# A change to a kernel

A Trainium2 kernel in Tile. Each change is traced through the code before it is run; then its result is given, and at the end why.

## The inputs

From the reference program:

~~~python
D_MODEL = 1024
BATCH = 1
SEQ = 512
DEPTH = 1
N_META = 16
BLOCK = 128
PAD_FRONT = BLOCK - N_META
HEAD_DIM = 64
FOX_HEADS = 8
SWA_Q_HEADS = 8
SWA_KV_HEADS = 2
WINDOW = 128
N_BUCKETS = 32
MAX_DISTANCE = 128
D_FF = 2816
EPS = 1e-6
NEG = -1e30
FORGET_BIAS_INIT = 2.0
FOX_W = FOX_HEADS * HEAD_DIM
SWA_QW = SWA_Q_HEADS * HEAD_DIM
SWA_KVW = SWA_KV_HEADS * HEAD_DIM
D_IN = 3 * FOX_W + FOX_HEADS + SWA_QW + 2 * SWA_KVW + 2 * D_MODEL
kernel_name = "hybrid_fox_swa_sink_macaron_meta"
_drawn_inputs = setup_inputs
def setup_inputs(seed: int = 0) -> dict:
    key = jax.random.key(seed)
    ks = jax.random.split(key, 24)
    f32 = jnp.float32
    def nrm(k, shape, scale):
        return jax.random.normal(k, shape, f32) * scale
    def gain(k, shape):
        return 1.0 + 0.1 * jax.random.normal(k, shape, f32)
    return {
        "x": nrm(ks[0], (BATCH, SEQ, D_MODEL), 1.0),
        "meta_tokens": nrm(ks[1], (N_META, D_MODEL), 1.0),
        "rel_bias_table": nrm(ks[2], (N_BUCKETS, SWA_Q_HEADS), 0.5),
        "ffn1_norm": gain(ks[3], (DEPTH, D_MODEL)),
        "ffn1_w_in": nrm(ks[4], (DEPTH, D_MODEL, 2 * D_FF), D_MODEL ** -0.5),
        "ffn1_w_out": nrm(ks[5], (DEPTH, D_FF, D_MODEL), D_FF ** -0.5),
        "mix_norm": gain(ks[6], (DEPTH, D_MODEL)),
        "w_in": nrm(ks[7], (DEPTH, D_MODEL, D_IN), D_MODEL ** -0.5),
        "forget_bias": FORGET_BIAS_INIT + 0.1 * jax.random.normal(ks[8], (DEPTH, FOX_HEADS), f32),
        "fox_q_norm": gain(ks[9], (DEPTH, HEAD_DIM)),
        "fox_k_norm": gain(ks[10], (DEPTH, HEAD_DIM)),
        "swa_q_norm": gain(ks[11], (DEPTH, HEAD_DIM)),
        "swa_k_norm": gain(ks[12], (DEPTH, HEAD_DIM)),
        "swa_sinks": nrm(ks[13], (DEPTH, SWA_Q_HEADS), 0.5),
        "w_branch_fox": nrm(ks[14], (DEPTH, FOX_W, D_MODEL), FOX_W ** -0.5),
        "w_branch_swa": nrm(ks[15], (DEPTH, SWA_QW, D_MODEL), SWA_QW ** -0.5),
        "w_out": nrm(ks[16], (DEPTH, D_MODEL, D_MODEL), D_MODEL ** -0.5),
        "ffn2_norm": gain(ks[17], (DEPTH, D_MODEL)),
        "ffn2_w_in": nrm(ks[18], (DEPTH, D_MODEL, 2 * D_FF), D_MODEL ** -0.5),
        "ffn2_w_out": nrm(ks[19], (DEPTH, D_FF, D_MODEL), D_FF ** -0.5),
    }
def setup_inputs(seed=0):
    import zlib
    import numpy as np
    out = dict(_drawn_inputs(seed))
    spreads = {}
    factors = {'forget_bias': 19.471,
     'fox_q_norm': 3.08,
     'fox_k_norm': 3.084,
     'swa_q_norm': 6.697,
     'swa_k_norm': 7.414,
     'swa_sinks': 8.0}
    for name, (base, spread) in spreads.items():
        noise = np.random.default_rng([zlib.crc32(name.encode()), seed]).standard_normal(out[name].shape)
        drawn = base * np.exp(spread * noise) if base else spread * noise
        out[name] = __import__('jax').numpy.asarray(drawn.astype(out[name].dtype))
    for name, factor in factors.items():
        out[name] = (out[name] * factor).astype(out[name].dtype)
    return out
~~~

## The kernel

This version passes the check below. Parts that the changes do not touch are left out, as marked.

~~~python
import math
from contextlib import ExitStack
import numpy as np
import concourse.bass as bass
import concourse.tile as tile
from concourse import mybir
from concourse.masks import make_identity
from concourse._compat import with_exitstack
F32 = mybir.dt.float32
F32R = mybir.dt.float32r
BF16 = mybir.dt.bfloat16
AF = mybir.ActivationFunctionType
ALU = mybir.AluOpType
AX = mybir.AxisListType
PSUM = bass.MemoryType.PSUM
DRAM = bass.MemoryType.DRAM
P = 128
D = 1024
KD = D // P
S = 512
M = 16
T = M + S
NB = S // P
DFF = 2816
NJ = DFF // 256
EPS = 1e-6
NEG = -1e30
HD = 64
PW = 4 * 264
LAG = 3
KG = [(0, 4), (4, 4), (8, 3)]
NU = DFF // P
NC = (4, 3)
TH = T // 2
def bc(ap, pos, n):
    dims = [list(d) for d in ap.ap]
    dims.insert(pos, [0, n])
    return bass.AP(tensor=ap.tensor, offset=ap.offset, ap=dims)
def rows(ap, n):
    return bass.AP(tensor=ap.tensor, offset=ap.offset, ap=[[0, n]] + [list(d) for d in ap.ap])
def weave(main, fill):
    done, out = 0, []
    for i, f in enumerate(main):
        out.append(f)
        upto = (i + 1) * len(fill) // len(main)
        out += fill[done:upto]
        done = upto
    return out
def nothing():
    pass
def run(steps):
    for f in steps:
        f()
@with_exitstack
def kernel_body(
    ctx: ExitStack,
    tc: tile.TileContext,
    x: bass.AP,
# ... lines 59 to 75 left out
):
    nc = tc.nc
    V, A, G, PE, SP = nc.vector, nc.scalar, nc.gpsimd, nc.tensor, nc.sync
    cp = ctx.enter_context(tc.tile_pool(name="const", bufs=1))
    wp = ctx.enter_context(tc.tile_pool(name="wts", bufs=3))
    xp = ctx.enter_context(tc.tile_pool(name="xs", bufs=8))
    dp = ctx.enter_context(tc.tile_pool(name="scr", bufs=1, space=DRAM))
    pp = ctx.enter_context(tc.tile_pool(name="ps", bufs=8, space=PSUM))
    nid = [0]
    def nm(s):
        nid[0] += 1
        return f"{s}_{nid[0]}"
    def psum():
        return pp.tile([P, 512], F32, tag="ps", name=nm("ps"))
    def hi(o, i, scale=None):
        if scale is None:
            return A.copy(o, i)
        return A.activation(o, i, AF.Identity, scale=scale)
    def lo(o, i, h, scale=None, eng=V):
        h = h.bitcast(F32)
        if scale is None:
            return eng.tensor_tensor(out=o, in0=i, in1=h, op=ALU.subtract)
        else:
            return V.scalar_tensor_tensor(out=o, in0=i, scalar=scale, in1=h, op0=ALU.mult, op1=ALU.subtract)
    pieces = []
    def ffn_pieces(wi, wo, token_major):
        nc_ = NC[token_major]
        for gi, (j0, n) in enumerate(KG):
            for u in range(2 * j0, 2 * (j0 + n)):
                if u < nc_:
# ... lines 106 to 108 left out
            if token_major:
                for mq in range(2):
                    for k in range(2 * j0, 2 * (j0 + n), 2):
                        pieces.append(("w", [(wo[mq][:, k : k + 2, :], 2, 512)]))
            else:
                for m in range(KD):
                    pieces.append(("w", [(wo[m][:, 2 * j0 : 2 * (j0 + n), :], 2 * n, 128)]))
    ffn_pieces(w1i, w1o, False)
    pool_from = len(pieces) + 8
    for c in (4, 2, 0, 5, 3, 1, 8, 6, 7):
        for k in (0, 4):
            pieces.append(("w", [(wm[c][:, k : k + 4, :], 4, 256)]))
            if c == 4:
                pieces[-1][1].append((wfa[:, k : k + 4, :], 4, 8))
    for m in range(KD):
        pieces.append(("w", [(wg[m], 8, 128)]))
    pool_to = len(pieces)
    for c in range(4):
        pieces += [("w", [(wg[KD + 2 * c + m], 8, 128)]) for m in range(2)]
        pieces += [("w", [(wbr[b, c], 4, 256)]) for b in range(2)]
    for hf in range(2):
        for m in range(KD):
            pieces.append(("w", [(wout[m], 8, 128)]))
    ffn_pieces(w2i, w2o, True)
    raws, split = {}, {}
    state = {"use": 0, "load": 0, "split": 0}
    shared = {}
    def load(*parts):
        raw = wp.tile([P, PW], F32, tag="raw", name=nm("raw"))
        for c0, ap in parts:
            SP.dma_start(raw[:, c0 : c0 + 128 * ap.shape[1]], ap)
        return raw
    def sums(g, u, gate, up):
        tb_, tc_ = (
            shared["tp"].tile([P, shared["w"]], F32, tag=t, name=nm(t), bufs=2)[:, :1024].rearrange("p (a c) -> p a c", c=512)
            for t in ("tb", "tc")
        )
        SP.dma_start(tb_[:, 0], gate[:, :4])
        SP.dma_start(tb_[:, 1], up[:, :4])
        G.dma_start(tb_.rearrange("p a c -> p (a c)"), up, accum_op=ALU.add)
        def rest():
            b21, b22 = g[:, 512:1024], u[:, 512:1024]
            V.tensor_tensor(out=tc_[:, 0], in0=tb_[:, 0], in1=b22, op=ALU.add)
            V.tensor_tensor(out=tc_[:, 1], in0=tc_[:, 0], in1=b21, op=ALU.add)
            return tc_.rearrange("p a c -> p (a c)"), 8, 128
        return tb_, rest
    def load_to(n):
        while state["load"] < min(n, len(pieces)):
# ... lines 157 to 159 left out
            if kind == "w":
# ... lines 161 to 163 left out
                raw = wp.tile([P, PW], F32, tag="raw", name=nm("raw"))
# ... lines 165 to 173 left out
            elif kind == "B":
                g = shared["g"]
                u = load((512, what[0][:, 4:]))
                tb_, rest = sums(g, u, shared["gate"], what[0])
                raws[c] = (tb_.rearrange("p a c -> p (a c)"), 8, 128)
                raws[c + 1] = rest
                raws[c + 2] = (u[:, 512:1024], 4, 128)
    def split_to(n):
        while state["split"] < min(n, len(pieces)):
            c = state["split"]
            load_to(c + 1)
            state["split"] += 1
            raw = raws.pop(c)
            if callable(raw):
                with tc.issue_after(shared["lo"]):
                    raw = raw()
            raw, nk, w = raw
            wh = wp.tile([P, PW], F32R, tag="wh", name=nm("wh"))
            wl = wp.tile([P, PW], F32R, tag="wl", name=nm("wl"))
            cut = nk * w // (1 if c else 2)
            for a in range(0, nk * w, cut):
                b = slice(a, a + cut)
                hi(wh[:, b], raw[:, b])
                i = lo(wl[:, b], raw[:, b], wh[:, b], eng=G if pool_from <= c < pool_to else V)
                shared["lo"] = getattr(i, "ins", i)
            split[c] = tuple(t[:, : nk * w].rearrange("p (k c) -> p k c", c=w) for t in (wh, wl))
    def piece():
        c = state["use"]
        state["use"] += 1
        split_to(c + 3)
        load_to(c + 5)
        return split.pop(c)
    def prod(outs, sH, sL, first, last, more=False):
        more = {"skip_group_check": True} if more else {}
        for ps, mH, mL in outs:
            PE.matmul(ps, sH, mH, start=first, stop=False, **more)
            PE.matmul(ps, sH, mL, start=False, stop=False, **more)
        for ps, mH, mL in outs:
            PE.matmul(ps, sL, mH, start=False, stop=last, **more)
    h1d = dp.tile([P, KD, S], F32, name="h1d")
    st1 = ExitStack()
    fp = st1.enter_context(tc.tile_pool(name="ffn1", bufs=1))
    hT = fp.tile([P, KD, T], F32, name="hT")
    stL = ExitStack()
    ip = stL.enter_context(tc.tile_pool(name="load", bufs=1))
    xt = [ip.tile([P, D], F32, name=f"xt{i}") for i in range(NB + 1)]
    gT = cp.tile([P, 3, KD], F32, name="gT")
    nhalf = cp.tile([P, 8], F32, name="nhalf")
    V.memset(nhalf, -0.5)
    warm = cp.tile([P, 8], F32, name="warm")
    A.dma_start(gT, gains)
    A.activation(warm, nhalf, AF.Silu)
    SP.dma_start(xt[1], x[0:P])
# ... lines 227 to 232 left out
    tb = ip.tile([P, 32], F32, name="tb32")
    oh = ip.tile([P, 512], F32, name="oh")
# ... lines 235 to 238 left out
    ident = cp.tile([P, P], F32, name="ident")
# ... lines 240 to 243 left out
    ones = cp.tile([P, 2], F32, name="ones")
    V.memset(ones, 1.0)
    sqacc = cp.tile([P, T], F32, name="sqacc")
    gmT, g2T = gT[:, 1], gT[:, 2]
    def rsq(o, i):
        G.tensor_tensor(out=o, in0=i, in1=nhalf[: i.shape[0], : i.shape[1]], op=ALU.pow)
    def tok_cols(i):
        return (0, M) if i == 0 else (M + P * (i - 1), P)
# ... lines 252 to 254 left out
    def spread(r, tiles, dst):
        for group in (tiles[:-4], tiles[-4:]):
            if not group:
                continue
            ps = psum()
            c = 0
            for j, _, n in group:
                PE.matmul(ps[:, c : c + n], bc(r[:n, j], 1, P), ident[:n, :n], start=True, stop=True)
                c += n
            V.tensor_copy(dst[:, group[0][1] : group[0][1] + c], ps[:, :c])
    class Blocks:
        def __init__(self, tiles):
            self.tiles = tiles
        def __getitem__(self, at):
            k = at[1]
            return self.tiles[k // 2][(at[0], k % 2) + tuple(at[2:])]
    def x_tile():
        return xp.tile([P, 2 * T], F32R, tag="x", name=nm("x"))
    def x_blocks(w):
        return Blocks([x_tile()[:, : 2 * w].rearrange("p (k c) -> p k c", c=w) for _ in range(KD // 2)])
    class Halves:
        def __init__(self, pool, xn, th):
            self.pool, self.xn, self.th, self.n = pool, xn, th, 0
            self.x = {}
        def of(self, tok, feat):
            return self.xn[:, 4 * feat : 4 * feat + 4, self.th * tok : self.th * (tok + 1)]
        def tile(self):
            self.n += 1
            t = x_tile() if self.n <= 8 else self.pool.tile([P, 4 * self.th], F32R, name=nm("x"), bufs=1)
            return t[:, : 4 * self.th].rearrange("p (k c) -> p k c", c=self.th)
        def parts(self, name, src):
            h, l = self.x[name] = self.tile(), self.tile()
            hi(h, src)
            lo(l, src, h)
        def part(self, name, src, k):
            if name not in self.x:
                self.x[name] = self.tile(), self.tile()
            h, l = self.x[name]
            return hi(h[:, k], src), lo(l[:, k], src, h[:, k])
        def diff(self, tag, a, b, op=ALU.subtract):
            t = shared["tp"].tile([P, shared["w"]], F32, tag=tag, name=nm(tag), bufs=2)
            t = t[:, : 4 * self.th].rearrange("p (k c) -> p k c", c=self.th)
            V.tensor_tensor(out=t, in0=a, in1=b, op=op)
            return t
        def sums(self):
            s = {}
            def s3():
                self.parts("S3", self.diff("tb", self.of(0, 0), self.of(1, 0)))
            def s1():
                s[1] = self.diff("tc", self.of(1, 0), self.of(1, 1))
                self.parts("S1", s[1])
            def s2():
                s[2] = self.diff("tb", s[1], self.of(0, 0))
                self.parts("S2", s[2])
            def s4():
                self.parts("S4", self.diff("tc", self.of(0, 1), s[2], ALU.add))
            return [s3, s1, s2, s4]
    class Units:
        def __init__(self, pool, X):
            self.pool, self.X, self.th = pool, X, X.th
        def new(self, tag, bufs, w=1):
            return self.pool.tile([P, w * self.th], F32, tag=tag, name=nm(tag), bufs=bufs)
        def product(self, ps, name, w, half, more=False, first=True, last=True):
            h, l = self.X.x[name]
            for k in range(4):
                prod(
                    [(ps[:, : self.th], h[:, k], l[:, k])],
                    w[0][:, 4 * half + k],
                    w[1][:, 4 * half + k],
                    k == 0 and first and not more,
                    k == 3 and last,
                    more,
                )
        def plain(self, dst, mixed):
            th, w, box = self.th, {}, {}
            names = (("A11", "A12"), ("A21", "A22"))
            def part(t, gu, half):
                if t == 0 and half == 0:
                    w[gu] = piece()
                    if gu == 0:
                        box["o"] = self.new("u", 2, 2)
                if half == 0:
                    box["ps", gu] = psum()
                ps = box["ps", gu]
                self.product(ps, names[t][half], w[gu], half, first=half == 0, last=half == 1)
                if half == 0:
                    return
                if gu == 0:
                    box[t] = self.new("s2", 2)
                    A.activation(box[t], ps[:, :th], AF.Silu)
                else:
                    o = box["o"]
                    V.tensor_tensor(out=o[:, th * t : th * t + th], in0=ps[:, :th], in1=box[t], op=ALU.mult)
                    if t:
                        aH, aL = dst()
                        hi(aH, o)
                        lo(aL, o, aH)
            turns = [(0, 0), (1, 0), (0, 1), (1, 1)] if mixed else [(0, 0), (0, 1), (1, 0), (1, 1)]
            return [lambda gu=gu, h=h: part(0, gu, h) for gu, h in turns] + [
                lambda gu=gu, h=h: part(1, gu, h) for gu in range(2) for h in range(2)
            ]
        def unit(self, aH, aL):
            th = self.th
            tt = lambda o, a, b, op: V.tensor_tensor(out=o, in0=a, in1=b, op=op)
            u2 = self.new("u2", 1)
            w = piece()
            b, a = psum(), psum()
            self.product(b, "A11", w, 0)
            p1 = self.new("p1", 2)
            A.copy(p1, b[:, :th])
            self.product(a, "A12", w, 1)
            g = self.new("g", 2)
            tt(g, a[:, :th], p1, ALU.add)
# ... lines 368 to 375 left out
            o = self.new("u", 2, 2)
            tt(o[:, th:], d[:, :th], p7, ALU.subtract)
            w = piece()
            self.product(b, "S2", w, 0, True)
            A.copy(u2, b[:, :th])
            self.product(c, "A22", w, 1, True)
            tt(o[:, th:], o[:, th:], u2, ALU.subtract)
            g = self.new("g", 2)
            tt(g, c[:, :th], u2, ALU.add)
            s2 = self.new("s2", 2)
            A.activation(s2, g, AF.Silu)
            w = piece()
            self.product(d, "S4", w, 0, True)
            tt(o[:, th:], o[:, th:], s2, ALU.mult)
            tt(o[:, :th], d[:, :th], u2, ALU.subtract)
            tt(o[:, :th], o[:, :th], s1, ALU.mult)
            hi(aH, o)
            lo(aL, o, aH)
    shared["tp"], shared["w"] = fp, 4 * TH
    xn = hT
    rin = cp.tile([P, NB + 1], F32, name="rin")
    V.memset(rin, 1.0)
    def entry_rms(tiles, eng):
        for i in tiles:
            n = ttile[i][1]
            sq = ip.tile([P, D], F32, tag="sq0", name=nm("sq0"), bufs=2)
            if eng[i] is A:
                A.activation(sq[:n], xt[i][:n], AF.Square, accum_out=rin[:n, i : i + 1])
                continue
            V.tensor_tensor_reduce(
                out=sq[:n],
                in0=xt[i][:n],
                in1=xt[i][:n],
                scale=1.0,
                scalar=0.0,
                op0=ALU.mult,
                op1=ALU.add,
                accum_out=rin[:n, i : i + 1],
            )
        c = slice(min(tiles), max(tiles) + 1)
        V.tensor_scalar(rin[:, c], rin[:, c], 1.0 / D, EPS, op0=ALU.mult, op1=ALU.add)
        rsq(rin[:, c], rin[:, c])
    def entry_scale(i, eng):
        n = ttile[i][1]
        if eng is A:
            A.activation(xt[i][:n], xt[i][:n], AF.Identity, scale=rin[:n, i : i + 1])
        else:
            V.tensor_scalar(xt[i][:n], xt[i][:n], rin[:n, i : i + 1], None, op0=ALU.mult)
    def to_features(hf, ks):
        c0, w = ehs[hf]
        pss = [psum() for _ in ks]
        for i in (1, 0, 2) if hf == 0 else (3, 4):
            c, n = ttile[i]
            for ps, k in zip(pss, ks):
                PE.transpose(ps[:, c - c0 : c - c0 + n], xt[i][:n, k * P : k * P + P], ident[:n, :n])
        return pss
    def enter_first():
        w = ehs[0][1]
        entry_rms((0, 1), {0: A, 1: V})
        entry_rms((2,), {2: V})
        entry_scale(1, A)
        entry_scale(0, V)
        entry_scale(2, V)
        split_to(1)
        pss = to_features(0, range(6))
        for k in range(KD):
            if k == 2:
                pss += to_features(0, (6, 7))
            if k == 4:
                with ExitStack() as st:
                    for i in last:
                        st.enter_context(tc.issue_after(getattr(i, "ins", i)))
                    split_to(2)
                    entry_rms((3, 4), {3: A, 4: A})
                    split_to(3)
                    for i in (3, 4):
                        entry_scale(i, V)
            g, ps = gT[:, 0, k : k + 1], pss[k][:, :w]
            if k % 2:
                A.activation(xn[:, k, :w], ps, AF.Identity, scale=g)
            else:
                V.tensor_scalar(xn[:, k, :w], ps, g, None, op0=ALU.mult)
            last = X.part(("A11", "A12")[k // 4], X.of(0, k // 4)[:, k % 4], k % 4)
    def enter_second(ks):
        c0, w = ehs[1]
        for k, ps in zip(ks, to_features(1, ks)):
            g = gT[:, 0, k : k + 1]
            A.activation(xn[:, k, c0 : c0 + w], ps[:, :w], AF.Identity, scale=g)
    vecd = dp.tile([8, 512], F32, name="vecd")
    biasd = dp.tile([8, P, 512], F32, name="biasd")
    def position_bias():
        ps = psum()
        PE.matmul(ps[:32], tb, oh, start=True, stop=True)
        vec = fp.tile([32, 512], F32, name="vec")
        V.tensor_copy(vec, ps[:32])
        A.dma_start(vecd, vec[:8])
    def bias_rows():
        SP.dma_start(biasd, bc(vecd, 1, P))
    xm = cp.tile([P, KD, P], F32R, tag="xm", name="xm")
    X = Halves(fp, xn, TH)
    ff1 = Units(fp, X)
    G.memset(xm.bitcast(F32), 0.0)
    enter_first()
    def early(X, ff, dsts, second, sums, more):
        u = [ff.plain(d, i == 0) for i, d in enumerate(dsts)]
        run(weave(u[0][:4] + u[1][:2], second))
        run(weave(u[0][4:] + [s for v in ([u[1][2:]] + u[2:]) for s in v], sums + more))
    def residual(i):
        c, n = ttile[i]
        xr = shared["acts"].tile([P, D], F32, tag="xr", name=nm("xr"), bufs=1)
        A.dma_start(xr[:n], x[P * (i - 1) : P * i] if i else meta)
        return lambda: turn(xr, c, n)
    def turn(xr, c, n):
        for k0 in (0, 4):
            ps = psum()
            for k in range(4):
                PE.transpose(ps[:, k * n : k * n + n], xr[:n, (k0 + k) * P : (k0 + k + 1) * P], ident[:n, :n])
            A.copy(hT[:, k0 : k0 + 4, c : c + n], ps[:, : 4 * n].rearrange("p (k c) -> p k c", c=n))
    got = {}
    def act(pool, w, u):
        j = u // 2
        if j not in got:
            got[j] = tuple(pool().tile([P, 2, w], F32R, tag=t, name=nm(t), bufs=4) for t in ("aH", "aL"))
        return got[j][0][:, u % 2], got[j][1][:, u % 2]
    def loaded():
        position_bias()
        stL.close()
        shared["acts"] = st1.enter_context(tc.tile_pool(name="acts", bufs=2))
    act1 = lambda u: act(lambda: shared["acts"], T, u)
    second = [
        nothing,
        lambda: enter_second(range(4)),
        lambda: enter_second(range(4, KD)),
        loaded,
        lambda: X.parts("A21", X.of(1, 0)),
        lambda: X.parts("A22", X.of(1, 1)),
    ]
    early(X, ff1, [lambda u=u: act1(u) for u in range(NC[0])], second, X.sums(), [nothing])
    for gi, (j0, n) in enumerate(KG):
        for u in range(max(2 * j0, NC[0]), 2 * (j0 + n)):
            later = [residual(i) for i in ((1,), (2,), (3, 0), (4,))[u - 4]] if u < 8 else []
            ff1.unit(*act1(u))
            run(later)
        acts = [got.pop(j) for j in range(j0, j0 + n)]
        if gi == 1:
            bias_rows()
        lastg = gi == len(KG) - 1
        if lastg:
            xH, xL = x_blocks(T), x_blocks(T)
        nk = 2 * n
        for m in range(KD):
            wH, wL = piece()
            pss = [psum() for _ in hs]
            for k in range(nk):
                aH, aL = acts[k // 2]
                prod(
                    [(p[:, :w], aH[:, k % 2, c0 : c0 + w], aL[:, k % 2, c0 : c0 + w]) for p, (c0, w) in zip(pss, hs)],
                    wH[:, k],
                    wL[:, k],
                    k == 0,
                    k == nk - 1,
                )
            for p, (c0, w) in zip(pss, hs):
                hv = hT[:, m, c0 : c0 + w]
                V.scalar_tensor_tensor(out=hv, in0=p[:, :w], scalar=0.5, in1=hv, op0=ALU.mult, op1=ALU.add)
            if lastg:
                hi(xH[:, m], hT[:, m], gmT[:, m : m + 1])
                lo(xL[:, m], hT[:, m], xH[:, m], gmT[:, m : m + 1])
                if m == 0:
                    A.activation(sqacc, hT[:, m], AF.Square)
                else:
                    sq = ff1.new("u", 2, 2)
                    A.activation(sq, hT[:, m], AF.Square)
                    V.tensor_tensor(out=sqacc, in0=sqacc, in1=sq, op=ALU.add)
                A.dma_start(h1d[:, m], hT[:, m, M:])
                G.tensor_copy(xm[:, m, 0:M], xH[:, m, :M].bitcast(F32))
                xm_last = G.tensor_copy(xm[:, m, 32 : 32 + M], xL[:, m, :M].bitcast(F32))
                xm_last = getattr(xm_last, "ins", xm_last)
    bm0 = cp.tile([P, 8, M], F32, name="bm0")
    def skew(e0, n, h0, nh):
        return bass.AP(
            tensor=biasd.tensor, offset=biasd.offset + h0 * P * 512 + e0, ap=[[511, P], [P * 512, nh], [1, n]]
        )
    identb = cp.tile([P, P], BF16, name="identb")
    V.tensor_copy(identb, ident)
    cmask = cp.tile([P, P], BF16, name="cmask")
    G.memset(cmask, 0.0)
    G.affine_select(cmask, cmask, pattern=[[-1, P]], compare_op=ALU.is_ge, fill=NEG, base=0, channel_multiplier=1)
    gq = cp.tile([P, 4], F32, name="gq")
    fb = cp.tile([P, 8], F32, name="fb")
    snk = cp.tile([P, 8], F32, name="snk")
    nsnk = cp.tile([P, 8], F32, name="nsnk")
    with tc.issue_after(xm_last):
        G.dma_start(bm0, skew(368, M, 0, 8))
        G.dma_start(gq, gqk)
        G.dma_start(fb, rows(fbias, P))
        G.dma_start(snk, rows(sinks, P))
    V.tensor_scalar(nsnk, snk, -1.0, None, op0=ALU.mult)
    st1.close()
    def tok_rms(tiles, r):
        ps = psum()
        nt = len(tiles)
        for j, c0 in enumerate(tiles):
            PE.matmul(ps[:, 2 * j : 2 * j + 2], sqacc[:, c0 : c0 + P], ones, start=True, stop=True)
        pv = ps[:, : 2 * nt].rearrange("p (t c) -> p t c", c=2)[:, :, 0]
        V.tensor_scalar(r, pv, 1.0 / D, EPS, op0=ALU.mult, op1=ALU.add)
        rsq(r, r)
    kp = ctx.enter_context(tc.tile_pool(name="keep", bufs=1))
    oA = kp.tile([P, 2, 4, S], F32, tag="o", name="oA")
    zA = kp.tile([P, KD, S], F32, tag="z", name="zA")
    stM = ExitStack()
    mp = stM.enter_context(tc.tile_pool(name="mix", bufs=2))
    r1 = cp.tile([P, NB + 1], F32, name="r1")
    r1sq = cp.tile([P, NB + 1], F32, name="r1sq")
    rb1 = cp.tile([P, S], F32, name="rb1")
    zf = cp.tile([P, NB + 1, 8], F32, name="zf")
    lf = cp.tile([P, 4, 8 * (NB + 1)], F32, name="lf")
    cbd = dp.tile([8, T], F32, name="cbd")
    def mix_rms():
        tok_rms([c0 for c0, _ in ttile], r1)
        V.tensor_tensor(out=r1sq, in0=r1, in1=r1, op=ALU.mult)
        V.tensor_scalar(r1sq, r1sq, 1.0 / HD, None, op0=ALU.mult)
    def tok_step(ps, i, w, k, width):
        c0, _ = ttile[i]
# ... lines 600 to 611 left out
    def tok_result(ps, i, width):
        if i:
            return ps[:, :width]
        t = new("hsq", [P, 264], F32, 3)
        A.copy(t[:M, :width], ps[32 : 32 + M, :width])
        V.tensor_tensor(out=t[:M, :width], in0=ps[:M, :width], in1=t[:M, :width], op=ALU.add)
        return t[:M, :width]
    def tok_chunk(alloc, tiles, evac, finish=None):
        w, box = [], {}
        def one(i, half):
            if not w:
                alloc()
                w.extend([piece(), piece()])
            if half == 0:
                box[i] = psum()
            for k in range(4 * half, 4 * half + 4):
                tok_step(box[i], i, w, k, 256)
            if half:
                box[i] = evac(i, tok_result(box[i], i, 256))
                if i - 1 in box and box[i - 1] is not None:
                    box[i - 1]()
        def end():
            if box[tiles[-1]] is not None:
                box[tiles[-1]]()
            finish()
        st = [lambda i=i, h=h: one(i, h) for i in tiles for h in range(2)]
        if finish is not None:
            st.append(end)
        return st
    def head_norm(ps, i, nh, raw, outs):
        n = M if i == 0 else P
        sq = new("hsq", [P, 264], F32, 3)
        ss = mp.tile([P, 8], F32, tag="hss", name=nm("hss"), bufs=4)
        src = ps[:n, : nh * HD].rearrange("p (h d) -> p h d", d=HD)
        A.activation(sq[:n, : nh * HD], ps[:n, : nh * HD], AF.Square)
        A.activation(raw, src, AF.Identity, scale=r1[:n, i : i + 1])
        V.tensor_reduce(
            out=ss[:n, :nh], in_=sq[:n, : nh * HD].rearrange("p (h d) -> p h d", d=HD), axis=AX.X, op=ALU.add
        )
        V.tensor_scalar(ss[:n, :nh], ss[:n, :nh], r1sq[:n, i : i + 1], EPS, op0=ALU.mult, op1=ALU.add)
        rsq(ss[:n, :nh], ss[:n, :nh])
        def scale():
            for o in outs:
                V.tensor_tensor(out=o, in0=raw, in1=bc(ss[:n, :nh], 2, HD), op=ALU.mult)
        return scale
    def new(tag, shape, dt=F32R, bufs=2):
        return mp.tile(shape, dt, tag=tag, name=nm(tag), bufs=bufs)
    def v_evac(v, i, src):
        n = M if i == 0 else P
        d = v[:n, i].rearrange("p (h r d) -> p h r d", r=2, d=HD)
        src = src.rearrange("p (h d) -> p h d", d=HD)
        hi(d[:, :, 0], src, r1[:n, i : i + 1])
        lo(d[:, :, 1], src, d[:, :, 0], r1[:n, i : i + 1])
    def both_halves(o, rows_, ps):
        other = slice(64 - rows_.start, 128 - rows_.start)
        tmp = new("hsq", [P, 264], F32, 3)[rows_, :256]
        if len(ps.shape) > 2:
            tmp = tmp.rearrange("p (a q) -> p a q", q=P)
        A.copy(tmp, ps[other])
        V.tensor_tensor(out=o, in0=ps[rows_], in1=tmp, op=ALU.add)
    def v_chunk(box):
        def alloc():
            box["v"] = new("v", [P, NB + 1, 512])
        return tok_chunk(alloc, range(NB + 1), lambda i, ps: v_evac(box["v"], i, ps))
    def qk_chunk(box, tag, tiles, gcol):
        off = M if tag == "q" else 0
        qn = {}
        parts = [(1, 2, 3, 4)] if off else [(0, 1, 2), (3, 4)]
        def alloc():
            if off:
                q = new("qH", [P, 4, S])
                box[tag] = q[:, :2], q[:, 2:]
            else:
                box[tag] = tuple(new(tag + x, [P, 2, 4 * P + 3 * M]) for x in "HL")
        def evac(i, ps):
            n = M if i == 0 else P
            qn[i] = new("qn", [P, 4, HD], F32, 6)
            return head_norm(ps, i, 4, qn[i][:n], [qn[i][:n]])
        def finish():
            g = gq[:, gcol : gcol + 1]
            dH, dL = box[tag]
            for pr in range(2):
                for part in parts:
                    ps = psum()
                    c = 0
                    for i in part:
                        n = ttile[i][1]
                        src = qn[i][:n, 2 * pr : 2 * pr + 2].rearrange("p h d -> p (h d)")
                        PE.transpose(ps[:, c : c + n], src, ident[:n, :n])
                        c += n
                    d0 = ttile[part[0]][0] - off
                    d = (slice(None), pr, slice(d0, d0 + c))
                    hi(dH[d], ps[:, :c], g)
                    lo(dL[d], ps[:, :c], dH[d], g)
        return tok_chunk(alloc, tiles, evac, finish)
    def log_forget():
        z = zf.rearrange("p t h -> p (t h)")
        a, e, u, l = (lf[:, j] for j in range(4))
        V.scalar_tensor_tensor(out=a, in0=z, scalar=-1.0, in1=z, op0=ALU.mult, op1=ALU.max)
        A.activation(e, a, AF.Exp, scale=-1.0)
        V.tensor_scalar(u, e, 1.0, None, op0=ALU.add)
        A.activation(l, u, AF.Ln)
        V.tensor_scalar(a, u, -1.0, None, op0=ALU.add)
        V.tensor_tensor(out=e, in0=e, in1=a, op=ALU.subtract)
        V.reciprocal(u, u)
        V.tensor_tensor(out=e, in0=e, in1=u, op=ALU.mult)
        V.tensor_tensor(out=l, in0=l, in1=e, op=ALU.add)
        V.scalar_tensor_tensor(out=l, in0=z, scalar=0.0, in1=l, op0=ALU.min, op1=ALU.subtract)
    def forget_sums():
# ... lines 721 to 728 left out
        V.tensor_copy(lt[:, M:], ps1[:8, :])
        V.tensor_tensor_scan(out=ct, data0=one, data1=lt, initial=0.0, op0=ALU.mult, op1=ALU.add)
        V.tensor_scalar(ct, ct, -8.0, None, op0=ALU.mult)
        A.dma_start(cbd, ct)
    def normalise(t, n, nmx, scol):
        l = new("l", [P, 2], F32, 8)
        A.activation(t, t, AF.Exp, bias=nmx, scale=-1.0, accum_out=l[:, 0:1])
        if scol is not None:
            A.activation(l[:, 1:2], nmx, AF.Exp, bias=scol)
            V.tensor_tensor(out=l[:, 0:1], in0=l[:, 0:1], in1=l[:, 1:2], op=ALU.add)
        V.reciprocal(l[:, 0:1], l[:, 0:1])
        V.tensor_scalar(t, t, l[:, 0:1], None, op0=ALU.mult)
    cbs = {}
    def load_cb(p):
        cbs[p] = new("cb", [P, 2, 544], F32)
        A.dma_start(cbs[p][:, :, :T], rows(cbd[2 * p : 2 * p + 2], P))
    def fox_unit(box, h, ip, before):
# ... lines 746 to 750 left out
        def scores():
            before()
            q, k, cb = box["q"], box["k"], cbs[h // 2]
            for i in (2 * ip, 2 * ip + 1):
# ... lines 755 to 758 left out
                init = 3.0e38
                for pi, (c0, w) in enumerate(spans):
                    ps = psum()
                    sq = (hb, hp // 2, slice(P * i, P * i + P))
                    sk = (hb, hp // 2, slice(c0, c0 + w))
                    last = pi == len(spans) - 1
                    prod([(ps[:, :w], k[0][sk], k[1][sk])], q[0][sq], q[1][sq], True, not last)
                    if last:
                        d0 = M + P * i - c0
                        PE.matmul(ps[:, d0 : d0 + P], identb, cmask, start=False, stop=True)
                    wv = min(w, nk - c0)
                    V.tensor_tensor_reduce(
                        out=t[:, c0 : c0 + wv],
                        in0=ps[:, :wv],
                        in1=cb[:, hh, c0 : c0 + wv],
                        scale=-0.125,
                        scalar=init,
                        op0=ALU.add,
# ... lines 777 to 779 left out
                    init = nmx[:, pi : pi + 1]
                normalise(t[:, :nk], nk, init, None)
                ts_.append(t)
        def turn():
            for gr in [list(range(j, min(j + 2, nt))) for j in range(0, nt, 2)]:
                ps = psum()
                pH, pL = new("pH", [P, 512], bufs=3), new("pL", [P, 512], bufs=3)
                for s, j in enumerate(gr):
                    c0, n = ttile[j]
                    a = 256 * s
# ... lines 790 to 801 left out
        def values():
            v = box["v"]
            pv = psum()
            for j in range(nt):
                n = ttile[j][1]
                pH, pL, c0 = pts[j]
                st = v[:n, j, P * hp : P * hp + P]
                PE.matmul(pv[:, :256], st, pH[:n, c0 : c0 + 256], start=j == 0, stop=False)
                PE.matmul(pv[:, :256], st, pL[:n, c0 : c0 + 256], start=False, stop=j == nt - 1)
            both_halves(o, hb, pv[:, :256])
        return scores, turn, values
    KS = P + M
    def kv_chunk(box):
        kd = {}
        def alloc():
            box["k"] = new("kH", [P, 2, 4 * P + 3 * M]), new("kL", [P, 2, 4 * P + 3 * M])
            box["v"] = new("v", [P, NB + 1, 512])
        def evac(i, ps):
            n = M if i == 0 else P
            kd[i] = new("qn", [P, 2, 2, HD], F32, 6)
            scale = head_norm(ps, i, 2, kd[i][:n, :, 1], [kd[i][:n, :, r] for r in range(2)])
            v_evac(box["v"][:, :, :256], i, ps[:n, P : 2 * P])
            return scale
        def view(t, g, off, n, cnt):
            b = t[:, g, off : off + n]
            return bass.AP(tensor=b.tensor, offset=b.offset, ap=[list(b.ap[0]), [KS, cnt], [1, n]])
# ... lines 828 to 843 left out
    def load_bias(g):
        b1s[g] = b1 = new("cb", [P, 4, KS + P], F32)
        A.dma_start(b1[:, :, :P], skew(256, P, 4 * g, 4))
        A.dma_start(b1[:, :, P:KS], skew(127, M, 4 * g, 4))
        A.dma_start(b1[:, :, KS:], skew(384, P, 4 * g, 4))
        G.affine_select(
            b1[:, :, :P], b1[:, :, :P], pattern=[[0, 4], [1, P]], compare_op=ALU.is_gt, fill=8.0 * NEG, base=0,
            channel_multiplier=-1,
        )
    def swa_unit(box, qbox, g, i, before):
# ... lines 854 to 858 left out
        tiles = [(0, M, P), (1, P, 0)] if i == 0 else [(i, P, 0), (0, M, P), (i + 1, P, KS)]
        def scores():
            before()
            q, k, b1 = qbox["q"], box["k"], b1s[g]
            for hp in range(2):
                t2 = new("t", [P, 544], F32, 4)
                for hh in (2 * hp, 2 * hp + 1):
# ... lines 866 to 876 left out
                    )
                    for pi, (a, b, bt) in enumerate(bias):
                        V.tensor_tensor_reduce(
                            out=t[:, a:b], in0=ps[:, a:b], in1=bt, scale=-0.125, scalar=init,
                            op0=ALU.add, op1=ALU.min, accum_out=nmx[:, pi : pi + 1],
                        )
                        init = nmx[:, pi : pi + 1]
                    normalise(t, nk, init, snk[:, h : h + 1])
                    ts_.append(t)
        def turn():
            for tt, n, c0 in tiles:
                ps = psum()
                for hh in range(4):
                    PE.transpose(ps[:n, P * hh : P * hh + P], ts_[hh][:, c0 : c0 + n], ident)
                pH, pL = new("pH", [P, 512], bufs=3), new("pL", [P, 512], bufs=3)
                hi(pH[:n], ps[:n])
                lo(pL[:n], ps[:n], pH[:n])
                pts.append((pH, pL))
        def values():
            v = box["v"]
            pv = psum()
            for j, ((tt, n, c0), (pH, pL)) in enumerate(zip(tiles, pts)):
                st = v[:n, tt, P * g : P * g + P]
                PE.matmul(pv, st, pH[:n], start=j == 0, stop=False)
                PE.matmul(pv, st, pL[:n], start=False, stop=j == len(tiles) - 1)
            pvv = pv.rearrange("p (a b q) -> p a b q", b=2, q=P)
            for par in range(2):
                hb = slice(64 * par, 64 * par + 64)
                both_halves(o[hb, :, P * i : P * i + P], hb, pvv[:, :, par])
        return scores, turn, values
    def feat_steps(wsrc, srcH, srcL, nk, c0, use, cuts=4, w=S):
        box = {}
        def part(j):
            if j == 0:
                box["w"] = wsrc()
                box["ps"] = psum()
            wH, wL = box["w"]
            for k in range(j * nk // cuts, (j + 1) * nk // cuts):
                prod(
                    [(box["ps"][:, :w], srcH[:, k, c0 : c0 + w], srcL[:, k, c0 : c0 + w])],
                    wH[:, k],
                    wL[:, k],
                    k == 0,
                    k == nk - 1,
                )
            if j == cuts - 1:
                use(box["ps"][:, :w])
        return [lambda j=j: part(j) for j in range(cuts)]
    def keep_gate(m):
        return lambda ps: V.tensor_tensor(out=zA[:, m], in0=ps, in1=rb1, op=ALU.mult)
    f0, f1, sw, q2, q3 = ({} for _ in range(5))
    every, toks = range(NB + 1), range(1, NB + 1)
# ... lines 929 to 936 left out
    for i in every:
        n = M if i == 0 else P
        ps = tok_result(ps0[i], i, 264)
        V.scalar_tensor_tensor(
            out=zf[:n, i], in0=ps[:, 256:264], scalar=r1[:n, i : i + 1], in1=fb[:n], op0=ALU.mult, op1=ALU.add
        )
        v_evac(f0["v"], i, ps[:, :256])
# ... lines 944 to 947 left out
    va = v_chunk(f1)
    run(ka[:-1] + [forget_sums, lambda: load_cb(0)] + qa[:LAG] + ka[-1:] + qa[LAG:-1] + va[:3] + qa[-1:] + va[3:5])
    spread(r1, [(i, P * (i - 1), P) for i in toks], rb1)
    def pre(h, ip):
        if h % 2 or not ip:
            return nothing
        return (lambda: load_cb(h // 2 + 1)) if h < 6 else (lambda: load_bias(0))
    gates = [s for m in range(KD) for s in feat_steps(piece, xH, xL, KD, M, keep_gate(m))]
    parts = [
        [fox_unit(f0, h, ip, pre(h, ip)) for h in range(4) for ip in range(2)],
        [fox_unit(f1, h, ip, pre(h, ip)) for h in range(4, 8) for ip in range(2)],
        [swa_unit(sw, q2, 0, i, (lambda: load_bias(1)) if i == 1 else nothing) for i in range(NB)],
        [swa_unit(sw, q3, 1, i, nothing) for i in range(NB)],
    ]
    k1, q1 = qk_chunk(f1, "k", every, 1), qk_chunk(f1, "q", toks, 0)
# ... lines 963 to 968 left out
    ]
    main = [[] for _ in parts]
    late = []
    for j, units in enumerate(parts):
        for scores, turn, values in units:
            if late:
                main[j - (units[0][0] is scores)].append(late[0])
            main[j].append(scores)
            main[j] += late[1:]
            late = [turn, values]
    main[-1] += late
    for m, f in zip(main, fills):
        run(weave(m, f))
    stM.close()
    stG = ExitStack()
    gp = stG.enter_context(tc.tile_pool(name="gates", bufs=1))
    yH = gp.tile([P, KD, S], F32R, name="yH")
    yL = gp.tile([P, KD, S], F32R, name="yL")
    oH = gp.tile([P, 2, 4, S], F32R, name="oH")
    oL = gp.tile([P, 2, 4, S], F32R, name="oL")
    for c in range(4):
        sA, sB = {}, {}
        def gate_b(m):
            def use(ps):
                z = gp.tile([P, S], F32, tag="gz", name=nm("gz"), bufs=3)
                V.tensor_tensor(out=z, in0=ps, in1=rb1, op=ALU.mult)
                sB[m] = gp.tile([P, S], F32, tag="sg", name=nm("sg"), bufs=3)
                A.activation(sB[m], z, AF.Sigmoid)
            return use
        for m in range(2):
            run(feat_steps(piece, xH, xL, KD, M, gate_b(m)))
        for m in range(2):
            sA[m] = gp.tile([P, S], F32, tag="sa", name=nm("sa"), bufs=3)
# ... lines 1002 to 1008 left out
        for m in range(2):
            mi = 2 * c + m
            cut = lambda w: tuple(t[:, :, m * P : m * P + P] for t in w)
            def use_f(ps):
                V.tensor_tensor(out=sA[m], in0=sA[m], in1=ps, op=ALU.mult)
            def use_s(ps):
                s = sB[m]
                V.tensor_tensor(out=s, in0=s, in1=ps, op=ALU.mult)
                V.tensor_tensor(out=s, in0=s, in1=sA[m], op=ALU.add)
                hi(yH[:, mi], s)
                lo(yL[:, mi], s, yH[:, mi])
            run(feat_steps(lambda: cut(wF), oH[:, 0], oL[:, 0], 4, 0, use_f))
            run(feat_steps(lambda: cut(wS), oH[:, 1], oL[:, 1], 4, 0, use_s))
    h2T = kp.tile([P, KD, S], F32, tag="z", name="h2T")
    x2 = kp.tile([P, KD, S], F32, tag="o", name="x2")
    for k in range(KD):
        A.dma_start(h2T[:, k], h1d[:, k])
    r2 = cp.tile([P, NB], F32, name="r2")
    def add_out(mi, c):
        def use(ps):
            hv = h2T[:, mi, c]
            V.tensor_tensor(out=hv, in0=hv, in1=ps, op=ALU.add)
            if mi == 0:
                A.activation(sqacc[:, c], hv, AF.Square)
            else:
                sq = gp.tile([P, S], F32, tag="gz", name=nm("sq2"), bufs=3)[:, : S // 2]
                A.activation(sq, hv, AF.Square)
                V.tensor_tensor(out=sqacc[:, c], in0=sqacc[:, c], in1=sq, op=ALU.add)
        return use
    def second_rms(hf):
        tiles = (2 * hf, 2 * hf + 1)
        tok_rms([P * i for i in tiles], r2[:, 2 * hf : 2 * hf + 2])
        return lambda: spread(r2, [(i, P * i, P) for i in tiles], rb1)
    def second_x(hf, k):
        c = slice(S // 2 * hf, S // 2 * (hf + 1))
        V.scalar_tensor_tensor(
            out=x2[:, k, c], in0=h2T[:, k, c], scalar=g2T[:, k : k + 1], in1=rb1[:, c], op0=ALU.mult, op1=ALU.mult
        )
    X2 = Halves(None, x2, S // 2)
    for hf in range(2):
        c = slice(S // 2 * hf, S // 2 * (hf + 1))
        for mi in range(KD):
            run(feat_steps(piece, yH, yL, KD, S // 2 * hf, add_out(mi, c), w=S // 2))
            if hf and mi == 0:
                second_rms(0)()
            elif hf and mi < 5:
                second_x(0, 2 * mi - 2)
                second_x(0, 2 * mi - 1)
                if mi % 2 == 0:
                    X2.parts(("A11", "A12")[mi // 2 - 1], X2.of(0, mi // 2 - 1))
    stG.close()
    def token_major():
        for i in range(NB):
            for hf in range(2):
                ps = psum()
                for k in range(4):
                    PE.transpose(ps[:, k * P : k * P + P], h2T[:, 4 * hf + k, P * i : P * i + P], ident)
                V.tensor_copy(h2[:, i, 512 * hf : 512 * hf + 512], ps)
    ap2 = ctx.enter_context(tc.tile_pool(name="acts2", bufs=2))
    shared["tp"], shared["w"] = ap2, 4 * (S // 2)
    X2.pool = ap2
    ff2 = Units(ap2, X2)
    act2 = lambda u: act(lambda: ap2, S, u)
    box2 = {}
    second = [
        lambda: box2.update(spread=second_rms(1)),
        lambda: box2["spread"](),
        lambda: [second_x(1, k) for k in range(4)],
        lambda: X2.parts("A21", X2.of(1, 0)),
        lambda: [second_x(1, k) for k in range(4, KD)],
        lambda: X2.parts("A22", X2.of(1, 1)),
    ]
    early(X2, ff2, [lambda u=u: act2(u) for u in range(NC[1])], second, X2.sums(), [])
    h2 = kp.tile([P, NB, D], F32, tag="o", name="h2")
    for gi, (j0, n) in enumerate(KG):
        for u in range(max(2 * j0, NC[1]), 2 * (j0 + n)):
            ff2.unit(*act2(u))
            if u == 5:
# ... lines 1087 to 1089 left out
        for mq in range(2):
            pss = [psum() for _ in range(NB)]
            for k0 in range(0, nk, 2):
                wH, wL = piece()
                for i in range(NB):
                    for k in (k0, k0 + 1):
                        aH, aL = acts[k // 2]
                        c = slice(P * i, P * i + P)
                        prod(
                            [(pss[i], wH[:, k - k0], wL[:, k - k0])], aH[:, k % 2, c], aL[:, k % 2, c], k == 0, k == nk - 1
                        )
            for i in range(NB):
                for c in (0, 256) if gi == len(KG) - 1 else (0,):
                    w = 256 if gi == len(KG) - 1 else 512
                    hv = h2[:, i, 512 * mq + c : 512 * mq + c + w]
                    V.scalar_tensor_tensor(
                        out=hv, in0=pss[i][:, c : c + w], scalar=0.5, in1=hv, op0=ALU.mult, op1=ALU.add
                    )
                    if gi == len(KG) - 1:
                        (A if c else SP).dma_start(out[P * i : P * i + P, 512 * mq + c : 512 * mq + c + w], hv)
def _bucket(d):
    if d < 16:
        return d
    return min(31, 16 + int(math.floor(math.log(d / 16.0) / math.log(8.0) * 16)))
def kernel(**inputs):
    import concourse.bacc as _bacc
    import concourse.tile as _tile
    from concourse import mybir as _mybir
    from concourse.bass_utils import run_bass_kernel_spmd as _run
    a = {k: np.asarray(v) for k, v in inputs.items()}
    def cols(w, n):
        k = w.shape[0] // P
        return w.reshape(k, P, w.shape[1] // n, n).transpose(2, 1, 0, 3)
    def feat(v):
        return v.reshape(-1, P).T
# ... lines 1125 to 1128 left out
    for e in range(512):
# ... lines 1130 to 1132 left out
        else:
            onehot[32, e] = 8.0 * NEG
    two = lambda v: np.concatenate([v, v])
    gqk = np.stack([two(a[n][0]) for n in ("fox_q_norm", "fox_k_norm", "swa_q_norm", "swa_k_norm")], axis=1)
    ins = {
        "x": a["x"][0],
        "meta": a["meta_tokens"],
# ... lines 1140 to 1157 left out
    for name, v in ins.items():
        arrays[f"in_{name}_dram"] = v = np.ascontiguousarray(v)
        args.append(nc.dram_tensor(f"in_{name}_dram", v.shape, _mybir.dt.from_np(v.dtype), kind="ExternalInput").ap())
    args.append(nc.dram_tensor("out_0_dram", (S, D), _mybir.dt.float32, kind="ExternalOutput").ap())
    with _tile.TileContext(nc) as tc:
        kernel_body(tc, *args)
    r = _run(nc, [arrays], core_ids=[0])
    return r.results[0]["out_0_dram"].reshape(1, S, D)
~~~

## The check

Each version is built for the chip and then run in the instruction-level simulator with its race detector on. The run must end, and the outputs must be finite and agree with the reference within bounds. A version can fail by a data race, a semaphore race, a deadlock, NaN or inf, wrong values, a read of memory that it has not written, or a refusal by the build. The simulator fills memory that was never written with NaN and refuses most reads of bytes that still belong to an earlier tile. Tile gives a tile its slot at its first write; tiles of one tag take their slots in the order in which the code first writes them, while other ready work may be reordered; a deadlock over slots is found when the kernel is built.

## Change 1, to the kernel above

~~~diff
--- before.py
+++ after.py
@@ -438,24 +438,30 @@
         entry_scale(2, V)
         split_to(1)
         pss = to_features(0, range(6))
+        done = []
+        def after(*ins):
+            st = ExitStack()
+            for i in ins:
+                st.enter_context(tc.issue_after(getattr(i, "ins", i)))
+            return st
         for k in range(KD):
             if k == 2:
                 pss += to_features(0, (6, 7))
-            if k == 4:
-                with ExitStack() as st:
-                    for i in last:
-                        st.enter_context(tc.issue_after(getattr(i, "ins", i)))
+            g, ps = gT[:, 0, k : k + 1], pss[k][:, :w]
+            with after(*[d[0] for d in done[-1:]], *[d[1] for d in done[-2:-1]]):
+                if k % 2 == 0:
+                    V.tensor_scalar(xn[:, k, :w], ps, g, None, op0=ALU.mult)
+                else:
+                    A.activation(xn[:, k, :w], ps, AF.Identity, scale=g)
+                done.append(X.part(("A11", "A12")[k // 4], X.of(0, k // 4)[:, k % 4], k % 4))
+            if k == 3:
+                with after(*done[-1]):
                     split_to(2)
-                    entry_rms((3, 4), {3: A, 4: A})
-                    split_to(3)
-                    for i in (3, 4):
-                        entry_scale(i, V)
-            g, ps = gT[:, 0, k : k + 1], pss[k][:, :w]
-            if k % 2:
-                A.activation(xn[:, k, :w], ps, AF.Identity, scale=g)
-            else:
-                V.tensor_scalar(xn[:, k, :w], ps, g, None, op0=ALU.mult)
-            last = X.part(("A11", "A12")[k // 4], X.of(0, k // 4)[:, k % 4], k % 4)
+        with after(*done[-1]):
+            split_to(3)
+            entry_rms((3, 4), {3: A, 4: A})
+            for i in (3, 4):
+                entry_scale(i, V)
     def enter_second(ks):
         c0, w = ehs[1]
         for k, ps in zip(ks, to_features(1, ks)):
@@ -476,10 +482,12 @@
     ff1 = Units(fp, X)
     G.memset(xm.bitcast(F32), 0.0)
     enter_first()
-    def early(X, ff, dsts, second, sums, more):
-        u = [ff.plain(d, i == 0) for i, d in enumerate(dsts)]
-        run(weave(u[0][:4] + u[1][:2], second))
-        run(weave(u[0][4:] + [s for v in ([u[1][2:]] + u[2:]) for s in v], sums + more))
+    def early(X, ff, dsts, second, sums, more, alone=0):
+        u = [ff.plain(d, i == 0 and not alone) for i, d in enumerate(dsts)]
+        run((u[0][:4] + u[1][:2])[:alone])
+        n = 4 if alone else 2
+        run(weave((u[0][:4] + u[1][:n])[alone:], second))
+        run(weave(u[0][4:] + [s for v in ([u[1][n:]] + u[2:]) for s in v], sums + more))
     def residual(i):
         c, n = ttile[i]
         xr = shared["acts"].tile([P, D], F32, tag="xr", name=nm("xr"), bufs=1)
@@ -510,7 +518,7 @@
         lambda: X.parts("A21", X.of(1, 0)),
         lambda: X.parts("A22", X.of(1, 1)),
     ]
-    early(X, ff1, [lambda u=u: act1(u) for u in range(NC[0])], second, X.sums(), [nothing])
+    early(X, ff1, [lambda u=u: act1(u) for u in range(NC[0])], second, X.sums(), [nothing], 6)
     for gi, (j0, n) in enumerate(KG):
         for u in range(max(2 * j0, NC[0]), 2 * (j0 + n)):
             later = [residual(i) for i in ((1,), (2,), (3, 0), (4,))[u - 4]] if u < 8 else []
~~~

### Trace

1. The hunks in order.
 - `enter_first`, helper: adds the list `done` and `after(*ins)`, which opens `tc.issue_after` for each instruction given.
 - `enter_first`, loop: evacuations of `pss[k]` into `xn[:, k, :w]` and the `X.part` splits are now traced behind earlier `hi`/`lo` instructions. `split_to(2)` moves from the top of k = 4 to the end of k = 3. `split_to(3)`, the `entry_rms((3, 4), ...)` and the two `entry_scale` calls move behind the loop. Touches tags `wh`, `wl`, `raw`, `ps`, `sq0`, `x` and the columns of `rin`.
 - `early`: new argument `alone`. `mixed` becomes false for unit 0 when `alone` is set. The first `alone` steps run without fill, and `n` is 4 instead of 2. Touches, among others, tags `ps`, `s2`, `u`, `wh`, `wl`, `raw`.
 - Call for `ff1`: passes 6. The call for `ff2` keeps `alone=0`.

2. Helper `after`. For k = 0, `done` is empty, so both slices are empty and the ExitStack holds nothing. For k = 1, `done[-1:]` gives the `hi` of k = 0, and `done[-2:-1]` is empty. For k = 5 it gives the `hi` of k = 4 and the `lo` of k = 3. `part` ends with `return hi(h[:, k], src), lo(l[:, k], src, h[:, k])`, so `d[0]` and `d[1]` are those two instructions. The edges lead from earlier traced instructions to later ones on the same engine, so alone they form no cycle. Closed by the `return` in `part`.

3. Do the moved statements in `enter_first` lose a producer? `pss` has 6 tiles, then 2 more at k = 2, so 8 in all against `bufs=8`. Each evacuation reads its own `pss[k]`. `xn[:, k, :w]` is written just before `X.of(0, k // 4)[:, k % 4]` reads it, and token half 0 lies in the first `ehs` range as it did before. `xt[3]` and `xt[4]` are scaled behind the loop, before `enter_second` transposes them. `sq0` has 2 slots for the two uses in the moved `entry_rms((3, 4), ...)`. Nothing here reads an unwritten byte.

4. Weight pieces before `early`: `split_to(1)`, `(2)` and `(3)` make `wh`/`wl` tiles for pieces 0, 1 and 2. The pool is `tc.tile_pool(name="wts", bufs=3)`, and `wh = wp.tile([P, PW], F32R, tag="wh", ...)` has no `bufs` override. After `enter_first` the three `wh` slots and the three `wl` slots are therefore taken.

5. The step lists. For `ff1`, `i == 0 and not alone` is false, so unit 0 has turns (0,0), (0,1), (1,0), (1,1) for (gu, half). Its steps 0..3 are token half 0 and its steps 4..7 are token half 1. Unit 1 has the same list. `(u[0][:4] + u[1][:2])[:6]` runs all six steps at once:
 - unit 0, gu 0: `piece()` returns piece 0; products with A11 and A12.
 - unit 0, gu 1: piece 1; A11, A12.
 - unit 1, gu 0: piece 2; A11, A12.
 All of these operands were written by `enter_first`. A21 and A22 are not touched yet, and `dst()` is called only under `if t`, so `shared["acts"]` is not needed yet. No missing producer here.

6. Next is `(u[0][:4] + u[1][:4])[6:]`, which is unit 1, gu 1, halves 0 and 1. `weave` with 2 main steps and 6 fills gives: unit 1 (gu 1, half 0), `nothing`, `enter_second(range(4))`, `enter_second(range(4, KD))`, unit 1 (gu 1, half 1), `loaded`, A21, A22. Then come unit 0's steps 4..7, unit 1's steps 4..7, and the rest. `loaded` sets `shared["acts"]` before unit 0's half 1 asks for it, which closes that concern.

7. How many pieces are live? In `plain`, `w[gu] = piece()` is stored when `t == 0 and half == 0` and is read again for t = 1. So pieces 0 and 1 are needed until unit 0's steps 4..7, and piece 2 until unit 1's steps 4 and 5. The first step of the second run takes piece 3 and multiplies with it at once: `self.product(ps, names[t][half], w[gu], half, ...)`. That makes four pieces in use, against three `wh` slots.

8. Was this already so before the change? There the first run held only `u[1][:2]`, so piece 2 was the last one multiplied before `u[0][4:]`. Piece 3 was split ahead by `split_to(c + 3)`, but no matmul before unit 0's half 1 needed it; its write could wait for the slot of piece 0. With `n = 2`, unit 1's gu 1 came after `u[0][4:]`. The old order keeps three live pieces, the new one four.

9. Can the scheduler escape by running unit 0's half 1 first? Its first write into PSUM is into a new `psum()` tile, since `part` takes `box["ps", gu] = psum()` at each half 0. All `psum()` tiles share tag `ps`, and tiles of one tag are first written in code order. In code, the tile of unit 1 gu 1 (call it X) is first written before the tile of unit 0, t = 1, gu 0 (call it Y).
 - X's first write is a matmul whose stationary operand is `wh` of piece 3.
 - `wh` of piece 3 is first written by `hi(wh[:, b], raw[:, b])`, once a `wh` slot is free.
 - The slots belong to pieces 0, 1 and 2. Piece 0 is freed after unit 0's t = 1, gu 0 products; piece 1 after its t = 1, gu 1 products; piece 2 after unit 1's t = 1, gu 0 products.
 - Piece 0's last products write Y, and Y may not be first written before X.
 The chain closes: X waits for `wh` 3, `wh` 3 for piece 0's release, that for Y, and Y for X.

10. Does freeing piece 1 or 2 first help? Their last products write PSUM tiles later still than Y, so they too stand behind X. More PSUM slots would not matter, because X blocks by its operand and not by a lack of banks. The tiles of `enter_second` also come after X and are held as well, so A21 and A22 cannot be made either. The cycle holds on every schedule.

11. Remaining places. Tag `s2` has 2 slots: unit 0 t = 0 and unit 1 t = 0 take them, and each is freed by its own `V.tensor_tensor`. Tag `u` has 2 slots, with one `box["o"]` per unit; unit 2's follows after unit 0's split to `aH`, `aL`. For `ff2`, `alone=0` gives an empty first run and `n = 2`, so the order is the old one. The lines left out in `ffn_pieces` and `load_to` decide what a piece loads, but every piece passes through `split_to` and takes one `wh` and one `wl` slot.

12. Weighing. The reordering in `enter_first` closes. The change of `n` to 4 puts products with a fourth weight piece in front of those that release any of three slots, and the PSUM tag order forbids the way round. This is certain and should be found while the kernel is being built, as a deadlock over slots, before any value is computed. The forecast is a deadlock.

Verdict before the run: it deadlocks (chance of passing: 4 in 100).

### Result

The version deadlocked.

~~~text
DeadlockException: Deadlock detected!
Tile wh_33_262 (needed by I-264, InstTensorCopy from kernel.py::92) is waiting for a slot of tag 'wh' of pool 'wts' (bufs=3); all of that tag's slots are held by wh_20_200, wh_24_218, wh_8_148.
Tile raw_39_298 (needed by I-299, InstDMACopy from kernel.py::168) is waiting for a slot of tag 'raw' of pool 'wts' (bufs=3); all of that tag's slots are held by raw_28_230, raw_29_232, raw_35_266.
If the tiles on a line above must be live at the same time, raise bufs= for their tag or give some of them another tag.
  line 1170, in kernel: with _tile.TileContext(nc) as tc:
~~~

## Trying a fix

Steps 7 to 10 found this fault. `wh_33_262` is the fourth piece of step 9; `wh_8_148`, `wh_20_200` and `wh_24_218` hold the `bufs=3` slots. The `raw_39_298` line is likely the same jam further up. `n = 4` set it off; `weave` must also keep fills without main steps.

~~~diff
--- before.py
+++ after.py
@@ -46,5 +46,5 @@
         out += fill[done:upto]
         done = upto
-    return out
+    return out + fill[done:]
 def nothing():
     pass
@@ -486,5 +486,5 @@
         u = [ff.plain(d, i == 0 and not alone) for i, d in enumerate(dsts)]
         run((u[0][:4] + u[1][:2])[:alone])
-        n = 4 if alone else 2
+        n = 2
         run(weave((u[0][:4] + u[1][:n])[alone:], second))
         run(weave(u[0][4:] + [s for v in ([u[1][n:]] + u[2:]) for s in v], sums + more))
~~~

With `n = 2` the six lone steps use pieces 0 to 2, and piece 3 is multiplied only after unit 0's second half frees piece 0. The middle main list is then empty, so `weave` must return all six fills; other calls gain nothing, as `done` already equals `len(fill)`. No slot is added. The remaining risk is a fault in the new `issue_after` order, hidden so far by the build stop; it looks small. Chance of passing: 89 in 100.

The patched version passed the check.

The run confirms that the build now orders the instructions and the check passes; the patched version was not run on a chip. The patch cures the fault and adds no slot. It gives up the change's `n = 4`: unit 1's gu 1 products no longer stand among the fills of `second`. The cause's reading of the `raw` line rests on the left-out lines of `load_to`. The `weave` hunk was not tested alone.

## Why change 1 failed

The deciding rule, that tiles of one tag are first written in code order, comes from the check's statement: the products that would give back a `wh` slot write later `ps` tiles than the blocked product does. Before the change, `u[1][:2]` and `u[1][2:]` kept unit 1's gu 1 behind `u[0][4:]`, so the fourth piece was multiplied only after pieces 0 and 1 had had their last use.

On a chip. The build stops while the instructions are being ordered, so no program exists and nothing reaches a chip.

The trace in hindsight. Step 7 decided it by counting four live pieces against three slots, and steps 9 and 10 closed the way round through the code order of the `ps` tag. The message confirms the blocked `wh` tile and exactly three holders. It does not show the `ps` order, so that link rests on the stated rule; the pass of the patched version, which adds no slot, agrees with it. The trace did not foresee the second blocked tag, `raw`. The lines of `load_to` were left out, but the count did not need them.

To carry over. When a reordering moves first uses of weight pieces ahead of the last uses of earlier ones, count the pieces live at once against the tag's `bufs`. Then check whether the releasing steps can run before the blocked one, given the code order of the output tiles' tag.
